# A change to a kernel

A Trainium2 kernel in Tile. Each change is traced through the code before it is run; then its result is given, and at the end why.

## The inputs

From the reference program:

~~~python
D_MODEL = 1024
BATCH = 1
SEQ = 1024
DEPTH = 1
DEC_BATCH = 8
DEC_SEQ = 16
PAST_LEN = 128
CHUNK = 64
LEFT_CHUNKS = 8
ATTN_REACH = LEFT_CHUNKS * CHUNK
N_HEADS_A = 8
HEAD_DIM_A = 64
D_A = N_HEADS_A * HEAD_DIM_A
REL_CLIP = 128
N_REL = 2 * REL_CLIP + 1
MLP_CHUNK = 128
N_GROUPS_B = 4
D_B = 512
GROUP_DIM_B = D_B // N_GROUPS_B
D_FF = ((8 * D_MODEL // 3 + 255) // 256) * 256
CONV_W = 3
N_BRANCH = 2
D_IN = 3 * D_A + 2 * D_B + N_BRANCH * D_MODEL
EPS = 1e-6
kernel_name = 'streaming_band_attn_spatial_gating_convffn'
_first_inputs = setup_inputs
_narrow_inputs = setup_inputs
~~~

The reference program's inputs, by name, type and shape:

~~~text
x_prompt: float32 [1, 1024, 1024]
x_sample: float32 [8, 16, 1024]
cache_attn_k: float32 [1, 8, 128, 8, 64]
cache_attn_v: float32 [1, 8, 128, 8, 64]
cache_ffn_conv: float32 [1, 8, 2, 2816]
c_prompt: float32 [1, 1024]
c_sample: float32 [8, 1024]
norm1_g: float32 [1, 1024]
norm2_g: float32 [1, 1024]
w_ada: float32 [1, 1024, 6144]
b_ada: float32 [1, 6144]
w_in: float32 [1, 1024, 4608]
q_norm_g: float32 [1, 64]
k_norm_g: float32 [1, 64]
rel_bias: float32 [1, 8, 257]
v_norm_g: float32 [1, 512]
w_spatial: float32 [1, 4, 128, 128]
b_spatial: float32 [1, 4, 128]
w_out_a: float32 [1, 512, 1024]
w_out_b: float32 [1, 512, 1024]
w_out: float32 [1, 1024, 1024]
w_ffn_in: float32 [1, 1024, 5632]
ffn_conv_w: float32 [1, 3, 2816]
ffn_conv_b: float32 [1, 2816]
w_ffn_out: float32 [1, 2816, 1024]
~~~

## The kernel

This version passes the check below. Parts that the changes do not touch are left out, as marked.

~~~python
from contextlib import ExitStack
from itertools import zip_longest
import concourse.bass as bass
import concourse.tile as tile
from concourse import mybir
from concourse._compat import with_exitstack
from concourse.masks import make_identity
F32 = mybir.dt.float32
F32R = mybir.dt.float32r
AF = mybir.ActivationFunctionType
ALU = mybir.AluOpType
AX = mybir.AxisListType
P = 128
D = 1024
KD = D // P
SEQ = 1024
NTP = SEQ // P
NT = NTP + 1
TOK = NT * P
CH = 384
NC = TOK // CH
QB = TOK // 4
DB, DS = 8, 16
H, DH = 8, 64
DA = H * DH
NPAIR = H // 2
NREL = 257
BAND = 640
DFF = 2816
NF = DFF // P
EPS = 1e-6
NEG = -1.0e30
@with_exitstack
def tile_layer(ctx: ExitStack, tc: tile.TileContext, io):
# ... lines 35 to 37 left out
    const = ctx.enter_context(tc.tile_pool(name="const", bufs=1))
    xp = ctx.enter_context(tc.tile_pool(name="xp", bufs=1))
    wp = ctx.enter_context(tc.tile_pool(name="wp", bufs=9))
    wst = ctx.enter_context(tc.tile_pool(name="wst", bufs=5))
    slot = ctx.enter_context(tc.tile_pool(name="slot", bufs=14))
    psums = ctx.enter_context(ExitStack())
    banks = {}
    def psum_phase(mm, tp, s):
        psums.close()
        pl = psums.enter_context(tc.tile_pool(name=f"psum{mm}{tp}{s}", bufs=1, space=bass.MemoryType.PSUM))
        banks.update(pool=pl, mm=mm, tp=tp, s=s)
    psum_phase(3, 3, 1)
    dram = ctx.enter_context(tc.tile_pool(name="dram", bufs=1, space=bass.MemoryType.DRAM))
    def dap(t, off, ap):
        return bass.AP(tensor=t.tensor, offset=t.offset + off, ap=ap)
    def stile(n, name, dt=F32):
        t = slot.tile([P, 1152], dt, tag="s", name=name)
        return t[:, :n]
    def mmps(name, n=512):
        return banks["pool"].tile([P, 512], F32, tag="mm", name=name, bufs=banks["mm"])[:, :n]
    def tpps(name, n=512):
        return banks["pool"].tile([P, 512], F32, tag="tp", name=name, bufs=banks["tp"])[:, :n]
    def sps2(name):
        return banks["pool"].tile([P, 2, 512], F32, tag="s", name=name, bufs=banks["s"])
    def split(hi, lo, src, eng=None):
        act.activation(hi, src, AF.Copy)
        (eng or dve).tensor_tensor(lo, src, hi.bitcast(F32), ALU.subtract)
    def load_w(src, shape, name, eng=None):
        n = 1
        for s in shape:
            n *= s
        st = wst.tile([P, 512], F32, tag="wst", name=f"{name}s")
        dst = st[:, :n]
        if len(shape) == 2:
            dst = dst.rearrange("p (a b) -> p a b", a=shape[0])
        if len(shape) == 3:
            dst = dst.rearrange("p (c a b) -> p c a b", c=shape[0], a=shape[1])
            for i in range(shape[0]):
                sp.dma_start(dst[:, i], src[:, i])
        else:
            sp.dma_start(dst, src)
        w = wp.tile([P, 2, 512], F32R, tag="w", name=name)
        split(w[:, 0, :n], w[:, 1, :n], st[:, :n], eng)
        return w
    def mm3(ps, pairs):
        n = len(pairs)
        for i, (ah, al, bh, bl) in enumerate(pairs):
            pe.matmul(ps, lhsT=ah, rhs=bh, start=(i == 0), stop=False)
            pe.matmul(ps, lhsT=ah, rhs=bl, start=False, stop=False)
            pe.matmul(ps, lhsT=al, rhs=bh, start=False, stop=(i == n - 1))
    def mm_tok(ps, xT, w, t, n):
        c, o = divmod(t * P, CH)
        hi, lo = xT[0][c], xT[1][c]
        mm3(ps, [(hi[:, k, o:o + P], lo[:, k, o:o + P], w[k][:, 0, :n], w[k][:, 1, :n]) for k in range(len(w))])
    def mm_feat(ps, xT, w, o, c):
        hi, lo = xT[0][c], xT[1][c]
        mm3(ps, [(w[k][:, 0, o:o + P], w[k][:, 1, o:o + P], hi[:, k, :], lo[:, k, :]) for k in range(len(w))])
    def new_xT(name):
        return [[xp.tile([P, KD, CH], F32R, tag=f"x{a}{c}", name=f"{name}{a}{c}") for c in range(NC)] for a in range(2)]
    ident = const.tile([P, P], F32, name="ident")
    make_identity(nc, ident)
    mhalf = const.tile([P, 4], F32, name="mhalf")
    pool.memset(mhalf, -0.5)
    def rstd_of(ss, n, width, pl, name):
        r = pl.tile([P, n], F32, tag=f"rs{n}", name=name, bufs=3)
        pool.tensor_scalar(r, ss, 1.0 / width, EPS, ALU.mult, ALU.add)
        pool.tensor_tensor(r, r, mhalf[:, 0:n], ALU.pow)
        return r
    NPAR = 2 * KD + KD + KD + 4 * NF + 1
    parT = const.tile([P, P], F32, name="parT")
    G2 = const.tile([P, KD, 9], F32, name="G2")
    S2 = const.tile([P, KD, 9], F32, name="S2")
    ada_d = dram.tile([3, P, 512], F32, name="ada_d")
    mb_d = dram.tile([KD, P, TOK], F32, name="mb_d")
    ga_d = dram.tile([KD, P, TOK], F32, name="ga_d")
    x1_d = dram.tile([TOK, D], F32, name="x1_d")
    aT_d = [dram.tile([P, TOK], F32, name=f"aT_d{f}") for f in range(NF)]
    rel_d = dram.tile([H, 512], F32, name="rel_d")
    relx_d = dram.tile([H, P, 512], F32, name="relx_d")
    x_p = io["x_prompt"].rearrange("b s d -> (b s) d")
    x_s = io["x_sample"].rearrange("b s d -> (b s) d")
    def xrows(t):
        return x_p[t * P:(t + 1) * P, :] if t < NTP else x_s
    w_in = io["w_in"][0]
    w_ada = io["w_ada"][0]
    cond = ctx_h.enter_context(tc.tile_pool(name="cond", bufs=1))
    cT = cond.tile([P, KD, 32], F32, name="cT")
    bp = ctx_h.enter_context(tc.tile_pool(name="bp", bufs=1))
    G1 = bp.tile([P, KD, 9], F32, name="G1")
    S1 = bp.tile([P, KD, 9], F32, name="S1")
    craw = stile(D, "craw")
    parr = cond.tile([P, P], F32, name="parr")
# ... lines 130 to 132 left out
    def load_x(c):
        buf = xp.tile([P, 3, D], F32, tag=f"x{c}2", name=f"xin{c}") if c < 2 else None
        for t in range(3 * c, 3 * c + 3):
            xts[t] = stile(D, f"x{t}") if buf is None else buf[:, t - 3 * c, :]
            sp.dma_start(xts[t], xrows(t))
            little()
            yield
    small = []
    def little():
        if small:
            sp.dma_start(*small.pop(0))
    def feat_rows(t):
        return t.rearrange("o (f p) -> (o f) p", p=P)
# ... lines 146 to 153 left out
    def load_ada(q):
        for u in (0, 2, 1, 3):
            dst = stile(D, f"adaw0_{q}_{u}").rearrange("p (k n) -> p k n", k=4)
            c0 = (u // 2) * D + q * 256
            r0 = (u % 2) * 512
            sp.dma_start(dst, w_ada[r0:r0 + 512, c0:c0 + 256].rearrange("(k r) n -> r k n", k=4))
            little()
            ada_u[q, u] = dst
            yield
    def both(*gens):
        for _ in zip_longest(*gens):
            pass
    both(load_ada(0), load_x(0))
    def load_block(src, n0, n, name, nk=KD, eng=None):
        return [load_w(src[k * P:(k + 1) * P, n0:n0 + n], [n], f"{name}_{k}", eng) for k in range(nk)]
    def load_pairs(src, n0, name, nk=KD):
        w = []
        for k in range(0, nk, 2):
            t = load_w(src[k * P:(k + 2) * P, n0:n0 + 256].rearrange("(k r) n -> r k n", k=2), [2, 256], f"{name}_{k}")
            w += [t[:, :, 0:256], t[:, :, 256:512]]
        return w
# ... lines 175 to 177 left out
    ps = tpps("cps")
# ... lines 179 to 181 left out
    def normalise(xt, pl, jk, nm):
        ss = pl.tile([P, 1], F32, tag="ss", name=f"{nm}ss", bufs=4)
        act.activation(jk, xt, AF.Square, accum_out=ss)
        r = rstd_of(ss, 1, D, pl, f"{nm}r")
        dve.tensor_scalar(xt, xt, r, None, ALU.mult)
    def transpose_k(c, k, xs, nm):
        ps = tpps(f"{nm}ps{c}_{k}", CH)
        for i in range(3):
            pe.transpose(ps[:, i * P:(i + 1) * P], xs[i][:, k * P:(k + 1) * P], ident)
        return ps
    def modulate(xT, c, k, x, G, S, pl, nm, tag="modt", bufs=3):
        npr = CH if c < NC - 1 else CH - P
        t = pl.tile([P, CH], F32, tag=tag, name=f"{nm}t{c}_{k}", bufs=bufs)
# ... lines 195 to 221 left out
    def ada_T(sb, g):
        pst = tpps(f"adat{g}")
        for b in range(4):
            pe.transpose(pst[:, b * P:(b + 1) * P], sb[:, b * P:(b + 1) * P], ident)
        return pst.rearrange("p (b j r) -> p j b r", b=4, j=4)
    def bc9(v):
        return v.unsqueeze(2).to_broadcast([P, KD, 9])
    h1T = new_xT("h1T")
    wv = []
    NE = 5
    vbps = [mmps(f"vbps{t}") for t in range(3)]
    jps = sps2("jps").rearrange("p a b -> p (a b)")
    def mm_tok_k(ps, xT, w, t, k, n):
        c, o = divmod(t * P, CH)
        ah, al = xT[0][c][:, k, o:o + P], xT[1][c][:, k, o:o + P]
        pe.matmul(ps, lhsT=ah, rhs=w[:, 0, :n], start=(k == 0), stop=False)
        pe.matmul(ps, lhsT=ah, rhs=w[:, 1, :n], start=False, stop=False)
        pe.matmul(ps, lhsT=al, rhs=w[:, 0, :n], start=False, stop=(k == KD - 1))
    def vb_early(q, c):
        for k in (2 * q, 2 * q + 1):
            for t in range(3 * c, min(3 * c + 3, NE)):
                mm_tok_k(vbps[t], h1T, wv[k], t, k, 512)
    def load_wv(q):
        for k in (2 * q, 2 * q + 1):
            wv.append(load_w(w_in[k * P:(k + 1) * P, 2048:2560], [512], f"wv_{k}", pool))
    def ada_mm(q):
        ps = tpps(f"adaps0_{q}", P)
        for k in range(KD):
            for j in range(4):
                pe.matmul(ps[32 * j:32 * j + 32, :], lhsT=cT[:, k, :], rhs=ada_u[q, 2 * (j // 2) + k // 4][:, k % 4, (j % 2) * P:(j % 2 + 1) * P], start=(k == 0), stop=(k == KD - 1))
        return ps
    def shift_scale(q, ps):
        sb = bp.tile([P, P], F32, tag="adasb", name=f"adasb0_{q}", bufs=2)
        dve.tensor_copy(sb, ps)
        pst = tpps(f"adat0_{q}", P)
        pe.transpose(pst, sb, ident)
        pv = pst.rearrange("p (j r) -> p j r", j=4)
        qs = slice(2 * q, 2 * q + 2)
        def per_feature(v):
            return v[:, qs].unsqueeze(2).to_broadcast([P, 2, 9])
        dve.tensor_tensor(G1[:, qs, :], pv[:, 2:4, 0:9], per_feature(adab[:, KD:]), ALU.add)
        dve.tensor_tensor(G1[:, qs, :], G1[:, qs, :], per_feature(n1g), ALU.mult)
        dve.tensor_tensor(S1[:, qs, :], pv[:, 0:2, 0:9], per_feature(adab[:, 0:KD]), ALU.add)
    def modulate_q(c, q):
        for k in (2 * q, 2 * q + 1):
            modulate(h1T, c, k, xk[c][k], G1, S1, bp, "h1")
    xk = []
    ps0 = ada_mm(0)
    ps = tpps("parps")
# ... lines 271 to 278 left out
    qgc = const.tile([P, 1], F32, name="qgc")
# ... lines 280 to 334 left out
    if True:
        vg = bp.tile([P, 512], F32, name="vg")
        sp.dma_start(vg, dap(io["v_norm_g"], 0, [[0, P], [1, 512]]))
        bsp = bp.tile([P, 4, P], F32, name="bsp")
# ... lines 339 to 341 left out
        wsT = bp.tile([P, 4, P], F32, name="wsT")
        ps = tpps("wsps")
# ... lines 344 to 347 left out
        wss = bp.tile([P, 4, P], F32, name="wss")
# ... lines 349 to 352 left out
        def mix_tile(t, vn):
            ws = wsT if t < NTP else wss
            mp = tpps(f"mixps{t}")
            for g in range(4):
                pe.matmul(mp[:, g * P:(g + 1) * P], lhsT=vn[:, g * P:(g + 1) * P], rhs=ws[:, g, :], start=True, stop=True)
            for g in range(4):
                md, ms, bs = mix[g][:, t * P:(t + 1) * P], mp[:, g * P:(g + 1) * P], bsp[:, g, :]
                if t == NTP:
                    md, ms = md.rearrange("p (b s) -> p b s", b=DB), ms.rearrange("p (b s) -> p b s", b=DB)
                    bs = bsp[:, g, 0:DS].unsqueeze(1).to_broadcast([P, DB, DS])
                dve.tensor_tensor(md, ms, bs, ALU.add)
# ... lines 364 to 371 left out
        for t in range(NT):
# ... lines 373 to 377 left out
            gv = bp.tile([P, 512], F32, tag="gv", name=f"gv{t}", bufs=2)
            act.activation(gv, ps, AF.Gelu_apprx_tanh)
            vn = bp.tile([P, 512], F32, tag="vn", name=f"vn{t}", bufs=2)
            ss = bp.tile([P, 1], F32, tag="ss", name=f"vss{t}", bufs=4)
# ... lines 382 to 391 left out
        for g in range(4):
# ... lines 393 to 395 left out
            for c in range(NC):
# ... lines 397 to 399 left out
                u = bp.tile([P, 512], F32, tag="gv", name=f"u{g}_{c}", bufs=2)[:, :CH]
# ... lines 401 to 435 left out
        for _ in ada_steps:
# ... lines 437 to 439 left out
    with tc.tile_pool(name="atp", bufs=1) as atp:
        kg = atp.tile([P, DH], F32, name="kg")
# ... lines 442 to 447 left out
        def out_rows(new, cached, t, c0, n):
            if t < NTP:
                return io[new].rearrange("o b s h d -> (o b s) (h d)")[(t - 4) * P:(t - 3) * P, c0:c0 + n]
            return io[cached].rearrange("o b s h d -> (o b s) (h d)")[:, c0:c0 + n]
# ... lines 452 to 469 left out
        def project_qk(p):
# ... lines 471 to 495 left out
            for t in range(NT):
                ps = mmps(f"qkps{p}_{t}", 2 * P)
                mm_tok(ps, h1T, w, t, 2 * P)
                qk = atp.tile([P, 2 * P], F32, tag="qk", name=f"qk{p}_{t}", bufs=3)
                act.activation(qk, ps, AF.Square)
                ss = atp.tile([P, 4], F32, tag="ss4", name=f"ss{p}_{t}", bufs=3)
# ... lines 502 to 515 left out
        def softmax_rows(s, ssum, m):
            dve.tensor_scalar(m, m, -1.0, None, ALU.mult)
            act.activation(s, s, AF.Exp, bias=m, accum_out=ssum)
            dve.reciprocal(ssum, ssum)
            dve.tensor_scalar(s, s, ssum, None, ALU.mult)
        def load_bias(p):
            bias = []
            for e in range(2):
                h = 2 * p + e
                b = atp.tile([P, BAND], F32, tag="bias", name=f"bias{h}", bufs=2)
                for i in range(2):
                    sp.dma_start(b[:, 192 * i:192 * (i + 1)], dap(rel_d, h * 512, [[0, P], [1, 192]]))
                sp.dma_start(b[:, 384:640], dap(relx_d, h * P * 512 + 254, [[511, P], [1, 256]]))
                pool.memset(b[0:64, 576:640], NEG)
                pool.memset(b[64:128, 0:64], NEG)
                bias.append(b)
            return bias
        def halves(e):
            return slice(64 * e, 64 * e + 64), slice(64 - 64 * e, 128 - 64 * e)
        qls = [atp.tile([P, 2, P], F32R, name=f"ql{i}") for i in range(2)]
        for ql in qls:
            pool.memset(ql.bitcast(F32), 0.0)
        def queries(p, t):
            qd = atp.tile([P, 2, P], F32R, tag="qd", name=f"qd{p}_{t}", bufs=2)
            ql = qls[t % 2]
            q = qf[:, t * P:(t + 1) * P]
            asked.add((p, t))
            act.activation(qd, q.unsqueeze(1).to_broadcast([P, 2, P]), AF.Copy)
            for e in range(2):
                hs, os_ = halves(e)
                pool.tensor_tensor(ql[hs, e, :], q[hs], qd[hs, e, :].bitcast(F32), ALU.subtract)
                dve.tensor_copy(qd[os_, e, :], q[hs])
            return qd, ql
        def attend(p, t, e, out):
# ... lines 550 to 556 left out
            L = min(BAND, (t + 1) * P)
# ... lines 558 to 568 left out
            s = atp.tile([P, BAND], F32, tag="sc", name=f"sc{p}_{t}_{e}", bufs=2)
            st = atp.tile([P, 4], F32, tag="st", name=f"st{p}_{t}_{e}", bufs=5)
# ... lines 571 to 573 left out
            pT = atp.tile([P, BAND], F32, tag="pT", name=f"pT{p}_{t}_{e}", bufs=3)
# ... lines 575 to 590 left out
        def sample_setup():
            qs = stile(DB * NPAIR * 32 + P, "qbd")
            bc, bn = qs[:, DB * NPAIR * 32:], atp.tile([P, DS], F32, name="bn")
# ... lines 594 to 603 left out
        def sample(b):
# ... lines 605 to 621 left out
            s = atp.tile([P, BAND], F32, tag="sc", name=f"ssc{b}", bufs=2)
            st = atp.tile([P, 4], F32, tag="st", name=f"sst{b}", bufs=5)
# ... lines 624 to 632 left out
            pT = atp.tile([P, BAND], F32, tag="pT", name=f"spT{b}", bufs=3)
# ... lines 634 to 640 left out
            ob = atp.tile([P, P], F32, tag="qk", name=f"sob{b}", bufs=3)
# ... lines 642 to 649 left out
        def gate_a(blk):
            wg = load_pairs(w_in, 2560 + 256 * blk, f"wga{blk}")
            for i in range(2):
                for c in range(NC):
                    ps = mmps(f"gaps{blk}_{i}_{c}", CH)
                    mm_feat(ps, h1T, wg, i * P, c)
                    g = wst.tile([P, 512], F32, tag="wst", name=f"ga{blk}_{i}_{c}")[:, :CH]
                    act.activation(g, ps, AF.Copy)
                    sp.dma_start(ga_d[2 * blk + i, :, c * CH:(c + 1) * CH], g)
                    yield
        for _ in project_v(0):
# ... lines 661 to 666 left out
        for _ in range(NT):
# ... lines 668 to 670 left out
        def rest(p):
            return [(qks[p], 0.3)] * 2
        def qk(p, n=NT):
            return [(qks[p], 2.7)] * n
        def gate(n):
            return [(gates, 3.9)] * n
# ... lines 677 to 681 left out
        live = []
        def step():
            for g in list(live):
                if next(g, live) is live:
                    live.remove(g)
# ... lines 687 to 706 left out
        while live:
            step()
    def gate_rows(g, j, gp, gs):
        base = (g * P + 32 * j) * 512
        sp.dma_start(gp, dap(ada_d, base, [[0, P], [1, 512]]))
        for b in range(DB):
            sp.dma_start(gs[DS * b:DS * (b + 1), :], dap(ada_d, base + (1 + b) * 512, [[0, DS], [1, 512]]))
# ... lines 714 to 728 left out
    with tc.tile_pool(name="mp", bufs=1) as mp_:
        for j in range(KD):
# ... lines 731 to 737 left out
            for c in range(NC):
# ... lines 739 to 741 left out
                m = mp_.tile([P, CH], F32, tag="m", name=f"m{j}_{c}", bufs=3)
# ... lines 743 to 745 left out
    NV = 306
    def staged(name, n=512):
        return wst.tile([P, 512], F32, tag="wst", name=name)[:, :n]
    class Operands:
        def __init__(self, u):
            self.u, self.g, self.r = u, {}, {}
        def raws(self, names):
            for n in names:
                self.r[n] = stile(4 * QB, f"raw{n}{self.u}").rearrange("p (k n) -> p k n", k=4)
        def slots(self, names):
            for n in names:
                self.g[n] = [stile(4 * QB, f"op{n}{self.u}", F32R).rearrange("p (k n) -> p k n", k=4)]
        def chunks(self, c, names):
            ts = [xp.tile([P, 10, QB], F32R, tag=f"x{a}{c}", name=f"op{self.u}{a}{c}") for a in range(2)]
            for i, n in enumerate(names[:4]):
                self.g[n] = [ts[i // 2][:, 4 * (i % 2):4 * (i % 2) + 4, :]]
            self.g[names[4]] = [t[:, 8:10, :] for t in ts]
        def at(self, op, k):
            r = []
            for part in "hl":
                g = self.g[op + part]
                r.append(g[0][:, k, :] if len(g) == 1 else g[k // 2][:, k % 2, :])
            return r
        def sum(self, dst, x, y, op, a=0, b=QB):
            dve.tensor_tensor(*(self.r[n][:, :, a:b] for n in (dst, x, y)), op)
        def split(self, op, src):
            h, l, r = self.g[op + "h"], self.g[op + "l"], [self.r[src]]
            n = max(len(h), len(l))
            for i in range(n):
                hh, ll, rr = (g[i] if len(g) == n else g[0][:, 2 * i:2 * i + 2, :] for g in (h, l, r))
                act.activation(hh, rr, AF.Copy)
                dve.tensor_tensor(ll, rr, hh.bitcast(F32), ALU.subtract)
        def modulated(self, name, k, x, o, on_act=True):
            t = self.r[name][:, k % 4, o:o + x.shape[-1]]
            if on_act:
                act.activation(t, x, AF.Identity, bias=S2[:, k, 0:1], scale=G2[:, k, 0:1])
            else:
                dve.tensor_scalar(t, x, G2[:, k, 0:1], S2[:, k, 0:1], ALU.mult, ALU.add)
        def modulated_samples(self, name, h, x, o):
            t = self.r[name][:, :, o:o + P].rearrange("p k (b s) -> p k b s", b=DB)
            ks = slice(4 * h, 4 * h + 4)
            for v, src, op in ((G2, x.rearrange("p (k b s) -> p k b s", k=4, b=DB), ALU.mult), (S2, t, ALU.add)):
                dve.tensor_tensor(t, src, v[:, ks, 1:9].unsqueeze(3).to_broadcast([P, 4, DB, DS]), op)
    def x1_T(ts, k, nm):
        ps = tpps(f"h2ps{nm}_{k}", P * len(ts))
        for i, t in enumerate(ts):
            pe.transpose(ps[:, i * P:(i + 1) * P], x1[t][:, k * P:(k + 1) * P], ident)
        return ps
    opnd = [Operands(0), Operands(1)]
    RAWS = ["11", "12", "21", "22"]
    SUMS = {"S1": ("S1", "21", "22", ALU.add), "S3": ("21", "11", "21", ALU.subtract), "S2": ("11", "S1", "11", ALU.subtract), "S4": ("12", "12", "11", ALU.subtract)}
    HOME = {"A11": "11", "A12": "12", "A22": "22", "S1": "S1", "S3": "21", "S2": "11", "S4": "12"}
    def sums(o, names, a=0, b=QB):
        for n in names:
            o.sum(*SUMS[n], a, b)
    def low_slot(o, n):
        o.slots([n + "l"])
        o.split(n, HOME[n])
    def transposed(tag, t, h):
        ps = tpps(f"h2ps{tag}_{h}")
        for i in range(4):
            pe.transpose(ps[:, i * P:(i + 1) * P], x1[t][:, (4 * h + i) * P:(4 * h + i + 1) * P], ident)
        return ps
    def between():
        o = opnd[0]
        yield 2, True, 0.65, 0.0
        o.raws(RAWS[:2])
        for k in range(KD):
            o.modulated(RAWS[k // 4], k, x1_T((0, 1, 2), k, "0")[:, 0:QB], 0)
            yield 2, True, 0.65, 0.0
        o.raws(RAWS[2:])
        o.chunks(0, ("A11h", "A11l", "A12h", "A12l", "A22h"))
        o.split("A11", "11")
        yield 2, True, 1.3, 1.4
        o.split("A12", "12")
        yield 4, True, 0.65, 0.0
        for k in range(KD):
            o.modulated(RAWS[2 + k // 4], k, x1_T((2, 3, 4), k, "1")[:, 32:32 + QB], 0)
            yield 4, True, 0.65, 0.0
        o.raws(["S1"])
        for n in ("S1", "S3", "S2", "S4"):
            sums(o, (n,))
            yield 4, True, 0.0, 1.4
        for n in ("S2", "S1"):
            o.slots((n + "h", n + "l"))
            o.split(n, HOME[n])
            yield 4, True, 1.3, 1.4
        yield 5, False, 1.3, 1.4
        o.chunks(1, ("S3h", "S3l", "A22l", "S4h", "S4l"))
        for n in ("S3", "A22", "S4"):
            o.split(n, HOME[n])
            yield 5, False, 1.3, 1.4
        o = opnd[1]
        o.raws(RAWS)
        yield 6, True, 0.95, 0.0
        for k in range(KD):
            ps = x1_T((4, 5, 6), k, "2")
            o.modulated(RAWS[k // 4], k, ps[:, 64:64 + QB], 0)
            o.modulated(RAWS[2 + k // 4], k, ps[:, 64 + QB:], 0)
            yield 6, True, 0.95, 0.0
        for n in ("A11", "A12"):
            o.slots((n + "h", n + "l"))
            o.split(n, HOME[n])
            yield 6, True, 1.3, 1.4
        o.raws(["S1"])
        yield 8, True, 0.0, 1.4
        for h in range(2):
            o.modulated_samples(RAWS[2 + h], h, transposed("S", NTP, h), QB - P)
            yield 8, True, 0.0, 1.4
        sums(o, ("S1", "S3"), QB - P, QB)
        yield 8, True, 0.0, 1.4
        sums(o, ("S2", "S4"), QB - P, QB)
        yield 8, True, 0.0, 1.4
    def last_tile():
        o = opnd[1]
        for h in range(2):
            ps = transposed("L", last, h)
            for i in range(4):
                o.modulated(RAWS[2 + h], 4 * h + i, ps[:, i * P:(i + 1) * P], 32, i % 2 == 0)
        yield
        sums(o, ("S1", "S3", "S2", "S4"), 0, QB - P)
        o.chunks(2, ("A22h", "A22l", "S1h", "S3h", "S2h"))
        low_slot(o, "S2")
        yield
        low_slot(o, "S1")
        yield
        low_slot(o, "S3")
        yield
        o.split("A22", "22")
        yield
        o.slots(["S4h"])
        low_slot(o, "S4")
        yield
    g1pool = ExitStack()
    ow = g1pool.enter_context(tc.tile_pool(name="ow", bufs=1))
    g1p, g1s, junk2 = (ow.tile([P, D], F32, name=n) for n in ("g1p", "g1s", "junk2"))
    for j in range(2):
        gate_rows(1, j, g1p[:, 512 * j:512 * (j + 1)], g1s[:, 512 * j:512 * (j + 1)])
    x1 = [stile(D, f"x1_{t}") for t in range(NT)]
    w_o = io["w_out"][0]
    wfi = io["w_ffn_in"][0].rearrange("(h k p) (a n) -> h p k a n", h=2, p=P, a=2)
    def up_weights(f, W):
        raw = {}
        for h in range(2):
            for a in range(2):
                t = staged(f"b{f}_{h}{a}")
                sp.dma_start(t.rearrange("p (k n) -> p k n", k=4), wfi[h, :, :, a, f * P:(f + 1) * P])
                raw[h, a] = t
        b11, b12, b21, b22 = raw[0, 0], raw[0, 1], raw[1, 0], raw[1, 1]
        def put(name, src):
            w = wp.tile([P, 2, 512], F32R, tag="w", name=f"w{name}_{f}")
            split(w[:, 0, :], w[:, 1, :], src)
            W[name] = w
        put("B11", b11)
        yield
        put("B21", b21)
        t3 = staged(f"t3_{f}")
        pool.tensor_tensor(t3, b22, b12, ALU.subtract)
        pool.tensor_tensor(b12, b12, b11, ALU.subtract)
        t1 = b12
        yield
        t2 = staged(f"t2_{f}")
        pool.tensor_tensor(t2, b22, t1, ALU.subtract)
        put("T2", t2)
        yield
        put("T1", t1)
        pool.tensor_tensor(b21, b21, t2, ALU.subtract)
        yield
        put("T3", t3)
        yield
        put("T4", b21)
        yield
        put("B22", b22)
        yield
    W = [{} for _ in range(NF)]
    ws = [up_weights(f, W[f]) for f in range(NF)]
    last = NTP - 1
    by_hand = ctx.enter_context(ExitStack())
    by_hand.enter_context(tc.manual_schedule(engines={pe.engine, act.engine, dve.engine}))
    passes = [(0, range(5)), (1, range(NT)), (0, (5, 6, 8, 7))]
    def wo_tiles(blk, i, wo):
        for k in range(KD):
            wo.append(load_w(w_o[k * P:(k + 1) * P, 512 * blk:512 * (blk + 1)], [512], f"wo{i}_{k}"))
            yield
    scaled_at = {}
    later = []
    step_n, halves_done = 0, [0] * NT
    credit = {"act": 0.0, "dve": 0.0}
    fill = between()
    item = next(fill)
    def spend(a, d):
        credit["act"] -= a
        credit["dve"] -= d
    def fill_in(e):
        while e is not None and min(credit.values()) > 0:
            t, scaled, a, d = e
            if not ((scaled_at.get(t, 1 << 20) <= step_n) if scaled else halves_done[t] == 2):
                break
            spend(a, d)
            e = next(fill, None)
        return e
    def scale_tile(t, ss):
        r = rstd_of(ss, 1, D, ow, f"x1n{t}r")
        later.append((step_n + 3, lambda: dve.tensor_scalar(x1[t], x1[t], r, None, ALU.mult)))
        scaled_at[t] = step_n + 5
    def square_tile(t):
        ss = ow.tile([P, 1], F32, tag="ss", name=f"x1n{t}ss", bufs=4)
        act.activation(junk2, x1[t], AF.Square, accum_out=ss)
        later.append((step_n + 1, lambda: scale_tile(t, ss)))
    def do_later():
        for e in [e for e in later if e[0] <= step_n]:
            later.remove(e)
            e[1]()
    wos = [[] for _ in passes]
    loads = [wo_tiles(blk, i, wos[i]) for i, (blk, _) in enumerate(passes)] + [ws[0]]
    for _ in loads[0]:
        pass
    for i, (blk, tiles) in enumerate(passes):
        for t in tiles:
            bs = slice(512 * blk, 512 * (blk + 1))
            xr = ow.tile([P, 512], F32, tag="xr", name=f"xr{blk}_{t}", bufs=4)
            sp.dma_start(xr, xrows(t)[:, bs])
# ... lines 968 to 970 left out
            for k in range(KD):
                w = wos[i][k]
                for n, (a, b) in enumerate(((hi, 0), (hi, 1), (lo, 0))):
                    pe.matmul(ps, lhsT=a[:, k, o:o + P], rhs=w[:, b, :], start=(k == n == 0), stop=(k == KD - 1 and n == 2))
                step_n += 1
                for e in credit:
                    credit[e] = min(credit[e] + 0.72, 2.0)
                if t == tiles[-1] and next(loads[i + 1], loads) is not loads:
                    spend(0.63, 0.69)
                do_later()
                item = fill_in(item)
            gt = g1p if t < NTP else g1s
            dve.tensor_tensor(x1[t][:, bs], ps, gt[:, bs], ALU.mult)
            (pool if i < 2 else dve).tensor_tensor(x1[t][:, bs], x1[t][:, bs], xr, ALU.add)
            spend(0.0, 0.7 if i < 2 else 1.4)
            halves_done[t] += 1
            if halves_done[t] == 2:
                spend(1.25, 0.75)
                sp.dma_start(x1_d[t * P:(t + 1) * P, :], x1[t])
                later.append((step_n + 2, lambda t=t: square_tile(t)))
    for _ in fill:
        pass
    while later:
        step_n += 1
        do_later()
    for _ in ws[0]:
        pass
    g1pool.close()
    fp = ctx.enter_context(tc.tile_pool(name="fp", bufs=1))
    glast = fp.tile([P, 512], F32, name="glast")
    ccT = fp.tile([P, 3, P], F32, name="ccT")
    def vtile(name, n=QB):
        return fp.tile([P, NV], F32, tag="v", name=name, bufs=16)[:, :n]
# ... lines 1004 to 1007 left out
    for i in range(3):
        n = min(P, 2 * DB * NF - i * P)
        sp.dma_start(ccr[0:n, i, :], ccsrc[i * P:i * P + n, :])
    ps = tpps("ccps")
    for i in range(3):
        pe.transpose(ps[:, i * P:(i + 1) * P], ccr[:, i, :], ident)
    dve.tensor_copy(ccT, ps[:, 0:3 * P].rearrange("p (a b) -> p a b", a=3))
    ccv = ccT.rearrange("p a b -> p (a b)")[:, 0:2 * DB * NF].rearrange("p (b j f) -> p f b j", b=DB, j=2)
    pool.memset(glast[:, 18 * NF:], 0.0)
    glv = glast[:, 0:18 * NF].rearrange("p (r f) -> p f r", f=NF)
    def product(ps, u, op, w, begin):
        n = 0
        for k in range(4):
            hi, lo = opnd[u].at(op, k)
            ks = slice(k * P, (k + 1) * P)
            for wj, x in ((0, hi), (0, lo), (1, hi)):
                pe.matmul(ps, lhsT=w[:, wj, ks], rhs=x, start=(begin and n == 0), stop=(n == 11), skip_group_check=True)
                n += 1
    halo = [None]
    def gate_rows_in(f, c, fill):
        gp = vtile(f"gp{f}_{c}", NV)
        if c == 0:
            pool.memset(gp[:, 0:2], 0.0)
        else:
            pool.tensor_copy(gp[:, 0:2], halo[0][:, QB:QB + 2])
        halo[0] = gp
        npr = min(QB, SEQ - c * QB)
        fill(gp[:, 2:2 + npr], 0, npr)
        sg = None
        if npr < QB:
            sg = gp[:, npr + 2:npr + 2 + DB * 18].rearrange("p (b s) -> p b s", b=DB)
            fill(sg[:, :, 2:18], npr, QB)
            dve.tensor_copy(sg[:, :, 0:2], ccv[:, f, :, :])
            dve.tensor_copy(glv[:, f, 0:2], gp[:, npr:npr + 2])
            dve.tensor_copy(glv[:, f, 2:18].rearrange("p (b j) -> p b j", b=DB), sg[:, :, 16:18])
        return gp, sg, npr
    def conv(f, c, gp, sg, npr):
        w0, w1, w2, bb = convw[:, 0, f:f + 1], convw[:, 1, f:f + 1], convw[:, 2, f:f + 1], convb[:, f:f + 1]
        gc = vtile(f"gc{f}_{c}")
        parts = [(gp[:, 0:npr], gp[:, 1:npr + 1], gp[:, 2:npr + 2], gc[:, :npr])]
        if sg is not None:
            parts.append((sg[:, :, 0:16], sg[:, :, 1:17], sg[:, :, 2:18], gc[:, npr:].rearrange("p (b s) -> p b s", b=DB)))
        for a0, a1, a2, g in parts:
            act.activation(g, a0, AF.Identity, bias=bb, scale=w0)
            dve.scalar_tensor_tensor(g, a1, w1, g, ALU.mult, ALU.add)
            dve.scalar_tensor_tensor(g, a2, w2, g, ALU.mult, ALU.add)
        act.activation(gc, gc, AF.Gelu_apprx_tanh)
        return gc
    def gated(f, c, gc, up):
        dve.tensor_tensor(gc, gc, up, ALU.mult)
        sp.dma_start(aT_d[f][:, c * QB:(c + 1) * QB], gc)
    def unit(f, u, W):
        ca, cb = 2 * u, 2 * u + 1
        X, Y, Z = (mmps(f"{n}{f}_{u}", QB) for n in "XYZ")
        product(X, u, "A11", W["B11"], True)
        x1c = vtile(f"x1c{f}_{u}")
        act.activation(x1c, X, AF.Copy)
        yield
        product(Y, u, "A12", W["B21"], True)
        def sum_in(dst, a, b):
            y, x = Y[:, a:b], x1c[:, a:b]
            if len(dst.shape) == 3:
                y, x = (v.rearrange("p (b s) -> p b s", b=DB) for v in (y, x))
            dve.tensor_tensor(dst, y, x, ALU.add)
# ... lines 1072 to 1086 left out
        def copy_in(dst, a, b):
            src = X[:, a:b]
            if len(dst.shape) == 3:
                src = src.rearrange("p (b s) -> p b s", b=DB)
            act.activation(dst, src, AF.Copy)
        gcb = conv(f, cb, *gate_rows_in(f, cb, copy_in))
        gated(f, cb, gcb, upb)
        yield
        product(Z, u, "S4", W["B22"], False)
        dve.tensor_tensor(u2, Z, u2, ALU.add)
        gated(f, ca, gca, u2)
        yield
    def conv_rows():
        tp = tpps("glt")
        for i in range(4):
            pe.transpose(tp[:, i * P:(i + 1) * P], glast[:, i * P:(i + 1) * P], ident)
        glo = staged("glo").rearrange("p (i n) -> p i n", i=4)
        dve.tensor_copy(glo, tp.rearrange("p (i n) -> p i n", i=4))
# ... lines 1105 to 1109 left out
        for i in range(1, 4):
            n = min(P, 18 * NF - i * P)
            sp.dma_start(cs_[i * P - n0:i * P - n0 + n, :], glo[0:n, i, :])
    def down_steps():
        for g in range(3):
            ts = range(3 * g, 3 * g + 3)
            acc, ops = {}, {}
            def weights(f):
                a = load_w(aT_d[f][:, g * CH:(g + 1) * CH], [CH], f"a{g}_{f}")
                w = [load_w(wfo[f * P:(f + 1) * P, hf * 512:(hf + 1) * 512], [512], f"wfo{g}_{f}_{hf}") for hf in range(2)]
                ops[f] = a, w
            def step(f, t, hf):
                a, w = ops[f]
                o = slice((t - 3 * g) * P, (t - 3 * g + 1) * P)
                if f == 0:
                    acc[t, hf] = mmps(f"fops{t}_{hf}")
                for i, (x, y) in enumerate(((0, 0), (0, 1), (1, 0))):
                    pe.matmul(acc[t, hf], lhsT=a[:, x, o], rhs=w[hf][:, y, :], start=(f == 0 and i == 0), stop=(f == NF - 1 and i == 2))
            weights(0)
            for f in range(NF - 2):
                if f:
                    weights(f)
                for t in ts:
                    for hf in range(2):
                        step(f, t, hf)
                        if g == 0 and f == 0:
                            yield
                if g == 0 and f == 0:
                    conv_rows()
                    g2p, g2s = stile(D, "g2p"), stile(D, "g2s")
                    for j in range(2):
                        gate_rows(2, 2 + j, g2p[:, 512 * j:512 * (j + 1)], g2s[:, 512 * j:512 * (j + 1)])
            for f in (NF - 2, NF - 1):
                weights(f)
            for t in ts:
                xr = stile(D, f"x1r{t}")
                sp.dma_start(xr, x1_d[t * P:(t + 1) * P, :])
                y = stile(D, f"y{t}")
                gt = g2p if t < NTP else g2s
                dst = io["o_yp"].rearrange("b s d -> (b s) d")[t * P:(t + 1) * P, :] if t < NTP else io["o_ys"].rearrange("b s d -> (b s) d")
                for hf in range(2):
                    for f in (NF - 2, NF - 1):
                        step(f, t, hf)
                    hs = slice(512 * hf, 512 * (hf + 1))
                    dve.tensor_tensor(y[:, hs], acc[t, hf], gt[:, hs], ALU.mult)
                    dve.tensor_tensor(y[:, hs], y[:, hs], xr[:, hs], ALU.add)
                    sp.dma_start(dst[:, hs], y[:, hs])
    prev = None
    late = last_tile()
    for f in range(NF):
        nxt = ws[f + 1] if f + 1 < NF else iter(())
        for u in range(2):
            g = unit(f, u, W[f])
            for i in range(5):
                next(g)
                if prev is not None and i < 2:
                    next(prev)
                if f == 0 and (u, i) >= (0, 1):
                    next(late, None)
                if u == 1 or i >= 3:
                    next(nxt, None)
                if (f, u) == (NF - 1, 1) and i >= 2:
                    next(down)
            prev = g
        if f == 0:
# ... lines 1175 to 1177 left out
    for _ in range(2):
        next(prev)
        next(down)
    for _ in down:
        pass
_INS = ["x_prompt", "x_sample", "cache_attn_k", "cache_attn_v", "cache_ffn_conv", "c_prompt", "c_sample",
        "norm1_g", "norm2_g", "w_ada", "b_ada", "w_in", "q_norm_g", "k_norm_g", "rel_bias", "v_norm_g",
        "w_spatial", "b_spatial", "w_out_a", "w_out_b", "w_out", "w_ffn_in", "ffn_conv_w", "ffn_conv_b", "w_ffn_out"]
_OUTS = [("o_yp", (1, 1024, 1024)), ("o_ys", (8, 16, 1024)), ("o_kp", (1, 1, 512, 8, 64)), ("o_vp", (1, 1, 512, 8, 64)),
         ("o_cp", (1, 1, 2, 2816)), ("o_ks", (1, 8, 16, 8, 64)), ("o_vs", (1, 8, 16, 8, 64)),
         ("o_spv", (1, 8, 16, 4, 128)), ("o_cs", (1, 8, 2, 2816))]
def kernel(**inputs):
# ... lines 1190 to 1194 left out
    for name in _INS:
        a = _np.ascontiguousarray(inputs[name])
        arrays[f"in_{name}_dram"] = a
        io[name] = nc.dram_tensor(f"in_{name}_dram", a.shape, mybir.dt.from_np(a.dtype), kind="ExternalInput").ap()
    for name, shape in _OUTS:
        io[name] = nc.dram_tensor(f"{name}_dram", shape, F32, kind="ExternalOutput").ap()
# ... lines 1201 to 1205 left out
~~~

## The check

Each version is built for the chip and then run in the instruction-level simulator with its race detector on. The run must end, and the outputs must be finite and agree with the reference within bounds. A version can fail by a data race, a semaphore race, a deadlock, NaN or inf, wrong values, a read of memory that it has not written, or a refusal by the build. The simulator fills memory that was never written with NaN and refuses most reads of bytes that still belong to an earlier tile. Tile gives a tile its slot at its first write; tiles of one tag take their slots in the order in which the code first writes them, while other ready work may be reordered; a deadlock over slots is found when the kernel is built.

## Change 1, to the kernel above

~~~diff
--- before.py
+++ after.py
@@ -801,72 +801,68 @@
     def low_slot(o, n):
         o.slots([n + "l"])
         o.split(n, HOME[n])
-    def transposed(tag, t, h):
-        ps = tpps(f"h2ps{tag}_{h}")
-        for i in range(4):
-            pe.transpose(ps[:, i * P:(i + 1) * P], x1[t][:, (4 * h + i) * P:(4 * h + i + 1) * P], ident)
-        return ps
+    ORDER = [NTP] + list(range(NTP))
     def between():
         o = opnd[0]
-        yield 2, True, 0.65, 0.0
+        yield 1, True, 0.65, 0.7
         o.raws(RAWS[:2])
+        for h in range(2):
+            ps = tpps(f"h2psS_{h}")
+            for i in range(4):
+                pe.transpose(ps[:, i * P:(i + 1) * P], x1[NTP][:, (4 * h + i) * P:(4 * h + i + 1) * P], ident)
+            o.modulated_samples(RAWS[h], h, ps, 0)
+            yield 1, True, 0.0, 1.4
         for k in range(KD):
-            o.modulated(RAWS[k // 4], k, x1_T((0, 1, 2), k, "0")[:, 0:QB], 0)
-            yield 2, True, 0.65, 0.0
+            o.modulated(RAWS[k // 4], k, x1_T((0, 1), k, "0")[:, 0:QB - P], P)
+            yield 1, True, 0.45, 0.0
         o.raws(RAWS[2:])
+        yield 2, False, 1.3, 1.4
         o.chunks(0, ("A11h", "A11l", "A12h", "A12l", "A22h"))
-        o.split("A11", "11")
-        yield 2, True, 1.3, 1.4
-        o.split("A12", "12")
-        yield 4, True, 0.65, 0.0
+        for n in ("A11", "A12"):
+            o.split(n, HOME[n])
+            yield 3, True, 1.3, 1.4
         for k in range(KD):
-            o.modulated(RAWS[2 + k // 4], k, x1_T((2, 3, 4), k, "1")[:, 32:32 + QB], 0)
-            yield 4, True, 0.65, 0.0
+            o.modulated(RAWS[2 + k // 4], k, x1_T((1, 2, 3), k, "1")[:, 32:32 + QB], 0)
+            yield 3, True, 0.65, 0.0
         o.raws(["S1"])
         for n in ("S1", "S3", "S2", "S4"):
             sums(o, (n,))
-            yield 4, True, 0.0, 1.4
+            yield 3, True, 0.0, 1.4
         for n in ("S2", "S1"):
             o.slots((n + "h", n + "l"))
             o.split(n, HOME[n])
-            yield 4, True, 1.3, 1.4
+            yield 3, True, 1.3, 1.4
         yield 5, False, 1.3, 1.4
         o.chunks(1, ("S3h", "S3l", "A22l", "S4h", "S4l"))
         for n in ("S3", "A22", "S4"):
             o.split(n, HOME[n])
             yield 5, False, 1.3, 1.4
+    def block_pair_1():
         o = opnd[1]
         o.raws(RAWS)
-        yield 6, True, 0.95, 0.0
         for k in range(KD):
-            ps = x1_T((4, 5, 6), k, "2")
+            ps = x1_T((3, 4, 5), k, "2")
             o.modulated(RAWS[k // 4], k, ps[:, 64:64 + QB], 0)
             o.modulated(RAWS[2 + k // 4], k, ps[:, 64 + QB:], 0)
-            yield 6, True, 0.95, 0.0
-        for n in ("A11", "A12"):
-            o.slots((n + "h", n + "l"))
-            o.split(n, HOME[n])
-            yield 6, True, 1.3, 1.4
+            yield
+        for t in (6, 7):
+            if t == 7:
+                for n in ("A11", "A12"):
+                    o.slots((n + "h", n + "l"))
+                    o.split(n, HOME[n])
+                    yield
+            for h in range(2):
+                ps = tpps(f"h2ps{t}_{h}")
+                for i in range(4):
+                    pe.transpose(ps[:, i * P:(i + 1) * P], x1[t][:, (4 * h + i) * P:(4 * h + i + 1) * P], ident)
+                    o.modulated(RAWS[2 + h], 4 * h + i, ps[:, i * P:(i + 1) * P], 32 + P * (t - 6))
+            yield
         o.raws(["S1"])
-        yield 8, True, 0.0, 1.4
-        for h in range(2):
-            o.modulated_samples(RAWS[2 + h], h, transposed("S", NTP, h), QB - P)
-            yield 8, True, 0.0, 1.4
-        sums(o, ("S1", "S3"), QB - P, QB)
-        yield 8, True, 0.0, 1.4
-        sums(o, ("S2", "S4"), QB - P, QB)
-        yield 8, True, 0.0, 1.4
-    def last_tile():
-        o = opnd[1]
-        for h in range(2):
-            ps = transposed("L", last, h)
-            for i in range(4):
-                o.modulated(RAWS[2 + h], 4 * h + i, ps[:, i * P:(i + 1) * P], 32, i % 2 == 0)
-        yield
-        sums(o, ("S1", "S3", "S2", "S4"), 0, QB - P)
+        sums(o, ("S1", "S3", "S2"))
         o.chunks(2, ("A22h", "A22l", "S1h", "S3h", "S2h"))
         low_slot(o, "S2")
         yield
+        sums(o, ("S4",))
         low_slot(o, "S1")
         yield
         low_slot(o, "S3")
@@ -919,10 +915,9 @@
         yield
     W = [{} for _ in range(NF)]
     ws = [up_weights(f, W[f]) for f in range(NF)]
-    last = NTP - 1
     by_hand = ctx.enter_context(ExitStack())
     by_hand.enter_context(tc.manual_schedule(engines={pe.engine, act.engine, dve.engine}))
-    passes = [(0, range(5)), (1, range(NT)), (0, (5, 6, 8, 7))]
+    passes = [(0, ORDER[:5]), (1, ORDER), (0, ORDER[5:])]
     def wo_tiles(blk, i, wo):
         for k in range(KD):
             wo.append(load_w(w_o[k * P:(k + 1) * P, 512 * blk:512 * (blk + 1)], [512], f"wo{i}_{k}"))
@@ -956,6 +951,7 @@
         for e in [e for e in later if e[0] <= step_n]:
             later.remove(e)
             e[1]()
+    pair1 = block_pair_1()
     wos = [[] for _ in passes]
     loads = [wo_tiles(blk, i, wos[i]) for i, (blk, _) in enumerate(passes)] + [ws[0]]
     for _ in loads[0]:
@@ -979,6 +975,8 @@
                     spend(0.63, 0.69)
                 do_later()
                 item = fill_in(item)
+                if i == 2 and t == tiles[-1]:
+                    next(pair1)
             gt = g1p if t < NTP else g1s
             dve.tensor_tensor(x1[t][:, bs], ps, gt[:, bs], ALU.mult)
             (pool if i < 2 else dve).tensor_tensor(x1[t][:, bs], x1[t][:, bs], xr, ALU.add)
@@ -990,11 +988,13 @@
                 later.append((step_n + 2, lambda t=t: square_tile(t)))
     for _ in fill:
         pass
+    for _ in ws[0]:
+        pass
+    next(pair1)
     while later:
         step_n += 1
         do_later()
-    for _ in ws[0]:
-        pass
+        next(pair1)
     g1pool.close()
     fp = ctx.enter_context(tc.tile_pool(name="fp", bufs=1))
     glast = fp.tile([P, 512], F32, name="glast")
@@ -1029,24 +1029,25 @@
         if c == 0:
             pool.memset(gp[:, 0:2], 0.0)
         else:
-            pool.tensor_copy(gp[:, 0:2], halo[0][:, QB:QB + 2])
-        halo[0] = gp
-        npr = min(QB, SEQ - c * QB)
-        fill(gp[:, 2:2 + npr], 0, npr)
+            pool.tensor_copy(gp[:, 0:2], halo[0])
+        npr = QB - P if c == 0 else QB
+        halo[0] = gp[:, npr:npr + 2]
+        fill(gp[:, 2:2 + npr], QB - npr, QB)
         sg = None
-        if npr < QB:
+        if c == 0:
             sg = gp[:, npr + 2:npr + 2 + DB * 18].rearrange("p (b s) -> p b s", b=DB)
-            fill(sg[:, :, 2:18], npr, QB)
+            fill(sg[:, :, 2:18], 0, P)
             dve.tensor_copy(sg[:, :, 0:2], ccv[:, f, :, :])
+            dve.tensor_copy(glv[:, f, 2:18].rearrange("p (b j) -> p b j", b=DB), sg[:, :, 16:18])
+        if c == 3:
             dve.tensor_copy(glv[:, f, 0:2], gp[:, npr:npr + 2])
-            dve.tensor_copy(glv[:, f, 2:18].rearrange("p (b j) -> p b j", b=DB), sg[:, :, 16:18])
         return gp, sg, npr
     def conv(f, c, gp, sg, npr):
         w0, w1, w2, bb = convw[:, 0, f:f + 1], convw[:, 1, f:f + 1], convw[:, 2, f:f + 1], convb[:, f:f + 1]
         gc = vtile(f"gc{f}_{c}")
-        parts = [(gp[:, 0:npr], gp[:, 1:npr + 1], gp[:, 2:npr + 2], gc[:, :npr])]
+        parts = [(gp[:, 0:npr], gp[:, 1:npr + 1], gp[:, 2:npr + 2], gc[:, QB - npr:])]
         if sg is not None:
-            parts.append((sg[:, :, 0:16], sg[:, :, 1:17], sg[:, :, 2:18], gc[:, npr:].rearrange("p (b s) -> p b s", b=DB)))
+            parts.append((sg[:, :, 0:16], sg[:, :, 1:17], sg[:, :, 2:18], gc[:, :P].rearrange("p (b s) -> p b s", b=DB)))
         for a0, a1, a2, g in parts:
             act.activation(g, a0, AF.Identity, bias=bb, scale=w0)
             dve.scalar_tensor_tensor(g, a1, w1, g, ALU.mult, ALU.add)
@@ -1112,7 +1113,7 @@
             sp.dma_start(cs_[i * P - n0:i * P - n0 + n, :], glo[0:n, i, :])
     def down_steps():
         for g in range(3):
-            ts = range(3 * g, 3 * g + 3)
+            ts = ORDER[3 * g:3 * g + 3]
             acc, ops = {}, {}
             def weights(f):
                 a = load_w(aT_d[f][:, g * CH:(g + 1) * CH], [CH], f"a{g}_{f}")
@@ -1120,7 +1121,7 @@
                 ops[f] = a, w
             def step(f, t, hf):
                 a, w = ops[f]
-                o = slice((t - 3 * g) * P, (t - 3 * g + 1) * P)
+                o = slice(ts.index(t) * P, (ts.index(t) + 1) * P)
                 if f == 0:
                     acc[t, hf] = mmps(f"fops{t}_{hf}")
                 for i, (x, y) in enumerate(((0, 0), (0, 1), (1, 0))):
@@ -1155,7 +1156,6 @@
                     dve.tensor_tensor(y[:, hs], y[:, hs], xr[:, hs], ALU.add)
                     sp.dma_start(dst[:, hs], y[:, hs])
     prev = None
-    late = last_tile()
     for f in range(NF):
         nxt = ws[f + 1] if f + 1 < NF else iter(())
         for u in range(2):
@@ -1165,7 +1165,7 @@
                 if prev is not None and i < 2:
                     next(prev)
                 if f == 0 and (u, i) >= (0, 1):
-                    next(late, None)
+                    next(pair1, None)
                 if u == 1 or i >= 3:
                     next(nxt, None)
                 if (f, u) == (NF - 1, 1) and i >= 2:
~~~

### Trace

1. The diff, in order.
- `transposed` goes; `ORDER = [8,0,1..7]` is new.
- `between()` puts the samples in columns 0:128 of raws 11/12 and prompt 0..159 after them; slot tag "s", PSUM tag "tp", xp tags x00/x10/x01/x11.
- `block_pair_1()` replaces the end of `between` and `last_tile`: opnd[1] raws, A11/A12 slots, `chunks(2)`, low slots.
- `passes` follows ORDER.
- `pair1` is advanced in the k loop of the last tile, once after `ws[0]`, and once per trip of `while later`.
- `gate_rows_in`, `conv`: samples move to chunk 0, halo becomes a slice.
- `down_steps`: `ts` and `o` follow ORDER.
- The unit loop advances `pair1`.

2. Do the columns cover the tokens? Chunk 0 is 128 samples plus prompt 0..159, from `x1_T((0, 1))[:, 0:160]` at offset 128. Chunk 1 is tiles 1..3 (128..511), columns 32:320, hence 160..447. Chunk 2 is tiles 3..5, 64:352, hence 448..735. Chunk 3 takes columns 352:384 (736..767), then tile 6 at 32 and tile 7 at 160, ending at 288. All columns are written once. Two or three tiles fit one 512-column bank.

3. Conv and halo. Chunk 0: npr = 160, gp 0:162, sg at 162..305, total 306 = NV. `fill(gp, 128, 288)` and `fill(sg, 0, 128)` cover it. The halo is gp[:, 160:162], the last two prompt columns. For c = 1..3, npr = 288 and the halo is 288:290. Output `gc[:, QB - npr:]` is 128: for c = 0 and the whole tile otherwise. glv columns 2:18 come at c = 0, 0:2 at c = 3; both precede `conv_rows`, which follows the last halves. The Pool copy reads SBUF only. Part of `unit` is left out, so its call order cannot be read in full.

4. Down projection. Column block g of aT_d holds 384 columns: g = 0 is tiles 8,0,1; g = 1 is 2,3,4; g = 2 is 5,6,7. `ts.index(t)` gives the offset, and gt, x1_d and dst use the real t. Consistent.

5. Chunk reuse in xp. `chunks(0)` is gated by `yield 2, False`: pass 1 has by then used tiles 0,1,2, and pass 2 uses only 4..7. `chunks(1)` waits for tile 5 in pass 2, after the last reader of tiles 3..5. `chunks(2)` is written after tile 7. No later reader remains.

6. Slots through `between()`: 14 of tag "s". Nine x1 tiles plus raws 11,12 is 11. x1[8] and x1[0] end, 21 and 22 arrive, x1[1] and x1[2] end: 9. S1 makes 10, S2h/S2l 12, raw 11 ends, S1h/S1l 13, raw S1 ends: 12. The splits of S3, A22 and S4 free 21, 22, 12: 9, namely x1[3..7] and four operand slots of opnd[0].

7. Does `pair1` start before those splits free raws? They wait for tile 5, with cost 1.4 of DVE credit against 0.72 a step. From about -0.15 after tile 5, they go out near steps 1, 3 and 5 of tile 6, ahead of tile 7. Four new raws make 13. After k = 7, x1[3..5] end: 10 live. Closed, with slack.

8. Is each x1 tile scaled when transposed? A tile finished at step n is squared at n+2, `scale_tile` runs at n+3, and its lambda is due at n+6. Tile 5 finishes eight steps before tile 7 begins, so it is scaled. During tile 7, eight `next(pair1)` calls do k = 0..7. The call after `ws[0]` does t = 6, whose scaling fell in step 6 of tile 7. Both close.

9. Tile 7, with n its last step. The `while later` loop:
- trip 1 (n+1): nothing due; `pair1` slots and splits A11.
- trip 2 (n+2): `square_tile(7)`; `pair1` splits A12.
- trip 3 (n+3): `scale_tile(7)` queues the multiply for n+6; `pair1` transposes x1[7] in both halves and modulates.
- trip 4 (n+4): `pair1` does `o.raws(["S1"])`, sums S1/S3/S2, `chunks(2)`, `low_slot(o, "S2")`.
- trip 5: S4 sum, `low_slot(o, "S1")`.
- trip 6 (n+6): at last `dve.tensor_scalar(x1[7], x1[7], r, ...)`.
So the transposes read x1[7] without its rstd. On its own that is finite and wrong for the last 128 prompt tokens.

10. That late multiply also keeps x1[7] alive until trip 6. Slots after t = 6: opnd[0] S2h,S2l,S1h,S1l (4), opnd[1] raws 11,12,21,22 (4), x1[7] (1): 9. Trip 1 adds A11h/A11l: 11. Trip 2 adds A12h/A12l: 13. Trip 4 writes S1: 14. Then `low_slot(o, "S2")` first-writes S2l: a fifteenth.

11. Could another slot free before S2l? Raw 11 holds S2, read by this very split and then by `sums(o, ("S4",))`; raw 12 is read by S4; 21 holds S3, 22 holds A22, and S1 is split later. The A11/A12 operands are read by the units, as `product(X, u, "A11", ...)` and `"A12"` print. The S1/S2 products lie in the left-out part of `unit`, but those operands are made for no other use. The old order had 14 with x1[7], which died at its transposes before S2l; the limit is exact.

12. Who waits? The S2l writer is `dve.tensor_tensor(ll, ...)`, and the multiply that must precede release of x1[7] is a later DVE instruction. `tc.manual_schedule` names dve.engine, so this order is as written; the Trainium skill's VectorE queue, strict FIFO ("PSUM — Partial Sum Buffer"), gives no way around it. DVE waits for a slot that only its own later instruction can free. The cycle closes.

13. Ranking: the slot cycle is met when the kernel is built, before any value exists. The stale-scale read of tile 7 would give wrong values only if the build got through. The forecast is a deadlock over tag "s", with wrong values as the lesser alternative.

Verdict before the run: it deadlocks (chance of passing: 3 in 100).

### Result

The version deadlocked.

~~~text
DeadlockException: Deadlock detected!
Tile t2_1_9613 (needed by I-9614, InstTensorTensor from kernel.py::904) is waiting for a slot of tag 'wst' of pool 'wst' (bufs=5); all of that tag's slots are held by b1_00_9541, b1_01_9543, b1_10_9545, b1_11_9547, t3_1_9571.
Tile opS2l1_9436 (needed by I-9438, InstTensorTensor from kernel.py::777) is waiting for a slot of tag 's' of pool 'slot' (bufs=14); all of that tag's slots are held by opA11h1_9399, opA11l1_9400, opA12h1_9405, opA12l1_9406, opS1h0_9063, opS1l0_9064, opS2h0_9056, opS2l0_9057, raw111_9275, raw121_9276, raw211_9277, raw221_9278, rawS11_9430, x1_7_8470.
If the tiles on a line above must be live at the same time, raise bufs= for their tag or give some of them another tag.
  line 1201, in kernel: with tile.TileContext(nc, schedule_with_timeline_sim=True) as tc:
~~~

## Trying a fix

Steps 9 to 12 found it: `opS2l1_9436` is the fifteenth tile against `bufs=14`, and `x1_7_8470` waits for its multiply in trip 6. `next(pair1)` in `while later` sets it off. The `t2_1_9613` line likely follows from the stalled vector queue. Tile 7's transposes must follow its scaling.

~~~diff
--- before.py
+++ after.py
@@ -995,5 +995,6 @@
         step_n += 1
         do_later()
-        next(pair1)
+        if NTP - 1 not in scaled_at:
+            next(pair1)
     g1pool.close()
     fp = ctx.enter_context(tc.tile_pool(name="fp", bufs=1))
~~~

Trips 1 and 2 still split A11 and A12; trip 3 sets `scaled_at[7]`, so `pair1` pauses until the unit loop, after the multiply. The transposes then end `x1[7]`: 12 live, 13 with S1, 14 with S2l. Later low slots each follow a freed raw and stay at 14. The remaining six steps fall at (0, 1) to (1, 1), as in `last_tile`. The risk is a hidden value fault in the reordered columns, or the left-out part of `unit`. Chance of passing: 90 in 100.

The patched version passed the check.

The run confirms the count within 14 slots and correct values in the simulator; the patched version was not run on a chip. The patch cures the fault: tile 7 is transposed after its multiply, which also removes the stale read of step 9. It gives up the overlap of `pair1` with trips 3 to 6; the reordered columns stay. No other printed place shows the slip. That the `wst` line is a consequence was not tested alone.

## Why change 1 failed

The rule is the code's `bufs=14` plus an order set by hand: under `tc.manual_schedule` a DVE instruction that waits for a slot also holds back each later DVE instruction, so the slot's release must not depend on one of those. Before the change `last_tile` ran in the unit loop, after `while later` had drained, so x1[7] was scaled and then transposed before S2l was written.

On a chip. The build stops while the instructions are being ordered, so no program exists and nothing reaches a chip.

The trace in hindsight. Steps 9 to 12 decided the case and hold: the trip table, the count, and the DVE order. Step 11 partly guessed that the S1/S2 operands stay live for left-out lines of `unit`; the message shows opS1h0, opS1l0, opS2h0 and opS2l0 held. The result also bears out where step 6's count ends for opnd[0], since those four are its only holders; the counts on the way there are not shown by the message. The second fault of step 9, transposes of x1[7] before its rstd multiply, was never run by itself.

To carry over. When a change interleaves a generator with a list of deferred instructions on a hand-ordered engine, write both out trip by trip. Check that each deferred write of a tile comes before the reads that need its value, and that the tile's last use on that engine comes before the first write there that can get a slot only from that tile.
